# A change to a kernel

A Trainium2 kernel in Tile for eight cores. Each change is traced through the code before it is run; then its result is given, and at the end why.

## The inputs

From the reference program:

~~~python
D_MODEL = 2048
BATCH = 1
SEQ = 256
DEPTH = 1
MIX_WIDTH = D_MODEL
POOL_WINDOWS = (2, 4, 8, 16)
N_POOL_GROUPS = len(POOL_WINDOWS)
POOL_WIDTH = MIX_WIDTH // 2
POOL_GROUP_DIM = POOL_WIDTH // N_POOL_GROUPS
FOURIER_WIDTH = MIX_WIDTH - POOL_WIDTH
N_FOURIER_HEADS = 4
FOURIER_HEAD_DIM = FOURIER_WIDTH // N_FOURIER_HEADS
N_EXPERT_GROUPS = 4
EXPERTS_PER_GROUP = 4
N_EXPERTS = N_EXPERT_GROUPS * EXPERTS_PER_GROUP
TOP_K_IN_GROUP = 2
EXPERT_FF = D_MODEL // 4
RMS_EPS = 1e-6
kernel_name = "hybrid_pool_fourier_hmoe_block"
_drawn_inputs = setup_float32
def setup_float32(seed: int = 0) -> dict:
    key = jax.random.key(0)
    ks = jax.random.split(key, 20)
    f32 = jnp.float32
    nrm = lambda k, shp, fan: jax.random.normal(k, shp, f32) * (fan ** -0.5)
    return {
        "x": jax.random.normal(ks[0], (BATCH, SEQ, D_MODEL), f32),
        "g_mix": 1.0 + 0.02 * jax.random.normal(ks[1], (D_MODEL,), f32),
        "w_in": nrm(ks[2], (D_MODEL, MIX_WIDTH), D_MODEL),
        "w_pool": nrm(ks[3], (N_POOL_GROUPS, POOL_GROUP_DIM, POOL_GROUP_DIM), POOL_GROUP_DIM),
        "pool_scale": 1.0 + 0.02 * jax.random.normal(ks[4], (POOL_WIDTH,), f32),
        "w_fourier": nrm(ks[5], (N_FOURIER_HEADS, FOURIER_HEAD_DIM, FOURIER_HEAD_DIM), FOURIER_HEAD_DIM),
        "w_out": nrm(ks[6], (MIX_WIDTH, D_MODEL), MIX_WIDTH),
        "g_ffn": 1.0 + 0.02 * jax.random.normal(ks[7], (D_MODEL,), f32),
        "w_group_router": nrm(ks[8], (D_MODEL, N_EXPERT_GROUPS), D_MODEL),
        "b_group_router": 0.01 * jax.random.normal(ks[9], (N_EXPERT_GROUPS,), f32),
        "w_expert_router": nrm(ks[10], (D_MODEL, N_EXPERTS), D_MODEL),
        "b_expert_router": 0.01 * jax.random.normal(ks[11], (N_EXPERTS,), f32),
        "w_gate": nrm(ks[12], (N_EXPERTS, D_MODEL, EXPERT_FF), D_MODEL),
        "w_up": nrm(ks[13], (N_EXPERTS, D_MODEL, EXPERT_FF), D_MODEL),
        "w_down": nrm(ks[14], (N_EXPERTS, EXPERT_FF, D_MODEL), EXPERT_FF),
        "g_final": 1.0 + 0.02 * jax.random.normal(ks[15], (D_MODEL,), f32),
    }
def setup_float32(seed=0):
    import zlib
    import numpy as np
    out = dict(_drawn_inputs(seed))
    spreads = {}
    factors = {'g_mix': 3.026,
     'pool_scale': 3.107,
     'g_ffn': 4.738,
     'b_group_router': 8.0,
     'b_expert_router': 15.216,
     'g_final': 7.556}
    for name, (base, spread) in spreads.items():
        noise = np.random.default_rng([zlib.crc32(name.encode()), seed]).standard_normal(out[name].shape)
        drawn = base * np.exp(spread * noise) if base else spread * noise
        out[name] = __import__('jax').numpy.asarray(drawn.astype(out[name].dtype))
    for name, factor in factors.items():
        out[name] = (out[name] * factor).astype(out[name].dtype)
    return out
def setup_inputs():
    return {k: jnp.asarray(v).astype(jnp.bfloat16) for k, v in setup_float32(0).items()}
~~~

## The kernel

This version passes the check below. Parts that the changes do not touch are left out, as marked.

~~~python
import numpy as np
import concourse.bass as bass
from concourse import mybir
from concourse.replica_groups import get_cc_xor_peer_info
F32 = mybir.dt.float32
F16 = mybir.dt.float16
BF = mybir.dt.bfloat16
ALU = mybir.AluOpType
AF = mybir.ActivationFunctionType
AX = mybir.AxisListType
CORES = ("core_a", "core_b", "hbm")
GROUPS = [list(range(8))]
EPS = 1e-6
GCAP = 128
ECAP = 64
NEG = -3.0e38
def input_shard_spec():
    return {
        "w_in": (None, CORES),
        "w_out": (None, CORES),
        "w_pool": (("core_b", "hbm"), None, None),
        "w_fourier": (("core_b", "hbm"), None, None),
# ... lines 23 to 28 left out
    }
def _mix_constants():
    n = 256
    t = np.arange(n)
# ... lines 33 to 35 left out
    token = np.zeros((8, 128, 2, 512), np.float16)
# ... lines 37 to 49 left out
        token[core] = both.reshape(2, 128, 512).transpose(1, 0, 2).astype(np.float16)
    return token
def _core_scalars():
    pack = np.zeros((8, 128, 16), np.float32)
    for core in range(8):
        pack[core, :, 0] = 1.0 if core < 4 else 0.0
        pack[core, :, 1] = 0.0 if core < 4 else 1.0
        pack[core, :, 2] = 256.0 * (core // 2)
        pack[core, :, 4 + core // 2] = 1.0
        for e in range(2):
            pack[core, :, 8 + e] = 2 * (core % 2) + e + 1
    return pack
def kernel(tc, ins, outs):
    nc = tc.nc
    token_c = nc.inline_tensor(_mix_constants().reshape(8 * 128, 1024), name="token_mix")
    core_c = nc.inline_tensor(_core_scalars().reshape(8 * 128, 16), name="core_scalars")
    info = mybir.DependencyInfo(mybir.DependencyClass.Sync, mybir.DependencyReason.DATA)
    with tc.sbuf_pool(name="sb", bufs=1) as sb, tc.psum_pool(name="ps", bufs=2) as ps, tc.manual_schedule():
        _body(tc, nc, ins, outs, token_c, core_c, info, sb, ps)
def _body(tc, nc, ins, outs, token_c, core_c, info, sb, ps):
    V, A, T, P = nc.vector, nc.scalar, nc.tensor, nc.gpsimd
    def bank(tag, dtype=F32):
        return ps.tile([128, 512 if dtype == F32 else 1024], dtype, name="bank" + tag + str(mybir.dt.size(dtype)), tag=tag)
    x_sb = sb.tile([128, 2, 2048], BF, name="x_sb", tag="x_sb")
    w_in = sb.tile([128, 16, 256], BF, name="w_in_sb")
    w_out = sb.tile([128, 16, 256], BF, name="w_out_sb")
    xT = sb.tile([128, 16, 256], BF, name="xT")
    mix_all = sb.tile([128, 8, 2, 256], F16, name="mix_all")
    st_all = sb.tile([128, 8, 50], F32, name="st_all")
    xs_all = sb.tile([128, 8, 256], F16, name="xs_all")
    xr = sb.tile([32, 8, 256], BF, name="xr")
    nudge_all = sb.tile([128, 8, 1], F32, name="nudge_all")
    part_in = [w_in[64 * (d % 2):64 * (d % 2) + 64, 8 * (d // 2):8 * (d // 2) + 8] for d in range(4)]
    fin_all = w_out[:].rearrange("p (r a) b -> p r (a b)", a=2)
    over_in = [xT[64 * (d % 2):64 * (d % 2) + 64, 8 * (d // 2):8 * (d // 2) + 8] for d in range(4)]
    with tc.collective(
        replica_groups=GROUPS, sems=15,
        shared_outs=[mix_all[:], st_all[:], xs_all[:], xr[:], nudge_all[:], w_in[:], w_out[:], xT[:]],
    ) as cc:
        zeros = sb.tile([128, 512], BF, name="zeros")
        V.memset(zeros[:], 0.0)
        epst = sb.tile([128, 1], F32, name="epst")
        V.memset(epst[:], EPS)
        ident = sb.tile([128, 128], BF, name="ident")
        ident16 = sb.tile([128, 128], F16, name="ident16")
        ident32 = sb.tile([128, 128], F32, name="ident32")
        P.memset(ident32[:], 0.0)
        P.affine_select(out=ident32[:], in_=ident32[:], compare_op=ALU.not_equal, fill=1.0, base=0,
                        pattern=[[-1, 128]], channel_multiplier=1)
        V.tensor_copy(ident[:], ident32[:])
        V.tensor_copy(ident16[:], ident32[:])
        def warm(count):
            for _ in range(count):
                T.matmul(bank("G")[:], lhsT=zeros[:, 0:128], rhs=zeros[:], start=True, stop=True)
        warm(7)
        xv = ins["x"][0].rearrange("(p j) d -> p j d", j=2)
        wv = ins["w_in"].rearrange("(k p) c -> p k c", p=128)
        ov = ins["w_out"].rearrange("(k p) c -> p k c", p=128)
        for h in range(2):
            nc.sync.dma_start(out=x_sb[:, h], in_=xv[:, h])
        for h in range(4):
            nc.sync.dma_start(out=w_in[:, 4 * h:4 * h + 4], in_=wv[:, 4 * h:4 * h + 4])
        vecs = sb.tile([18, 128], BF, name="vecs")
        A.dma_start(out=vecs[0:16, :], in_=ins["g_mix"].rearrange("(k p) -> k p", p=128))
        A.dma_start(out=vecs[16:18, :], in_=ins["pool_scale"].rearrange("(k p) -> k p", p=128))
        std = sb.tile([128, 2], F32, name="std")
        A.activation(std[:, 0:1], epst[:], AF.Sqrt)
        pid = nc.sync.partition_id()
        token = sb.tile([128, 2, 512], F16, name="token_sb")
        nc.sync.dma_start(out=token[:].rearrange("p a b -> p (a b)"), in_=token_c[bass.ds(pid * 128, 128), :])
        wf = sb.tile([128, 2, 256], BF, name="wf")
        nc.sync.dma_start(out=wf[:], in_=ins["w_fourier"][0].rearrange("(p k) c -> p k c", k=2))
        wp = sb.tile([128, 2, 256], BF, name="wp")
        nc.sync.dma_start(out=wp[:], in_=ins["w_pool"][0].rearrange("(p k) c -> p k c", k=2))
        core = sb.tile([128, 16], F32, name="core_sb")
        nc.sync.dma_start(out=core[:], in_=core_c[bass.ds(pid * 128, 128), :])
        gB = sb.tile([128, 256], BF, name="gB")
        nc.sync.dma_start(out=gB[:], in_=ins["g_ffn"][bass.ds(pid * 256, 256)].rearrange("(o c) -> o c", o=1).to_broadcast([128, 256]))
        stream = []
        for h in range(4):
            stream.append(nc.sync.dma_start(out=w_out[:, 4 * h:4 * h + 4], in_=ov[:, 4 * h:4 * h + 4]))
        wr = sb.tile([128, 2, 20], BF, name="wr")
        P.dma_start(out=wr[:, :, 0:4], in_=ins["w_group_router"].rearrange("(k p) c -> p k c", p=128))
        P.dma_start(out=wr[:, :, 4:20], in_=ins["w_expert_router"].rearrange("(k p) c -> p k c", p=128))
        bias = sb.tile([128, 20], BF, name="bias")
        P.dma_start(out=bias[:, 0:4], in_=ins["b_group_router"].rearrange("(o c) -> o c", o=1).to_broadcast([128, 4]))
        P.dma_start(out=bias[:, 4:20], in_=ins["b_expert_router"].rearrange("(o c) -> o c", o=1).to_broadcast([128, 16]))
        gf4 = sb.tile([4, 512], BF, name="gf4")
        gv = ins["g_final"].rearrange("(q h d c) -> d q h c", q=2, h=2, d=2)
        for d in range(2):
            P.dma_start(out=gf4[2 * d:2 * d + 2].rearrange("q (h c) -> q h c", h=2), in_=gv[d])
        wg = [sb.tile([128, 16, 512], BF, name=f"wg{e}") for e in range(2)]
        wu = [sb.tile([128, 16, 512], BF, name=f"wu{e}") for e in range(2)]
        wd = [[sb.tile([128, 8, 256], BF, name=f"wd{e}{d}") for d in range(4)] for e in range(2)]
        for e in range(2):
            for dst, src in ((wg[e], ins["w_gate"]), (wu[e], ins["w_up"])):
                v = src[e].rearrange("(k p) f -> p k f", p=128)
                for h in range(8):
                    stream.append(nc.sync.dma_start(out=dst[:, 2 * h:2 * h + 2], in_=v[:, 2 * h:2 * h + 2]))
        vd = [ins["w_down"][e].rearrange("(p k) (q d c) -> p (k q) d c", k=4, q=2, d=4) for e in range(2)]
        for d in range(4):
            for k in range(2):
                for e in range(2):
                    cuts = (4, 6, 8) if (d, k, e) == (3, 1, 1) else (4 * k, 4 * k + 4)
                    for lo, hi in zip(cuts, cuts[1:]):
                        stream.append(nc.sync.dma_start(out=wd[e][d][:, lo:hi], in_=vd[e][:, lo:hi, d, :]))
        for i in range(5, len(stream)):
            tc.add_manual_dep(stream[i].ins, stream[i - 4].ins.name, info, reason="pace the weight stream")
        before = sb.tile([128, 128], BF, name="before")
        P.memset(before[:], 1.0)
        P.affine_select(out=before[:], in_=before[:], compare_op=ALU.is_gt, fill=0.0, base=0,
                        pattern=[[1, 128]], channel_multiplier=-1)
        ones = sb.tile([128, 128], BF, name="ones")
        P.memset(ones[:], 1.0)
        index4 = sb.tile([128, 4], F32, name="index4")
        P.iota(index4[:], pattern=[[1, 4]], base=0, channel_multiplier=0, allow_small_or_imprecise_dtypes=True)
        slots = sb.tile([128, 4, GCAP], F16, name="slots")
        P.iota(slots[:], pattern=[[256, 4], [1, GCAP]], base=0, channel_multiplier=0, allow_small_or_imprecise_dtypes=True)
        goff = sb.tile([128, 2, 4], BF, name="goff")
        P.iota(goff[:], pattern=[[0, 2], [256, 4]], base=0, channel_multiplier=0, allow_small_or_imprecise_dtypes=True)
        wr24 = sb.tile([128, 2, 24], F32, name="wr24")
        P.memset(wr24[:], 0.0)
        bias24 = sb.tile([128, 24], F32, name="bias24")
        P.memset(bias24[:], NEG)
        slot1 = sb.tile([128, ECAP], F16, name="slot1")
        P.iota(slot1[:], pattern=[[1, ECAP]], base=1, channel_multiplier=0, allow_small_or_imprecise_dtypes=True)
        pairs = sb.tile([128, 64], F32, name="pairs")
        P.memset(pairs[:], 1.0)
        P.affine_select(out=pairs[:], in_=pairs[:], compare_op=ALU.is_ge, fill=0.0, base=0,
                        pattern=[[-2, 64]], channel_multiplier=1)
        P.affine_select(out=pairs[:], in_=pairs[:], compare_op=ALU.is_ge, fill=0.0, base=1,
                        pattern=[[2, 64]], channel_multiplier=-1)
        quads = sb.tile([128, 2, 32, 2], F32, name="quads")
        P.tensor_tensor(quads[:].rearrange("p d t q -> p d (t q)")[:, 0].rearrange("p (t q) -> p t q", q=2),
                        pairs[:, 0:32].unsqueeze(2).to_broadcast([128, 32, 2]), pairs[:, 32:64].unsqueeze(2).to_broadcast([128, 32, 2]), ALU.add)
        P.tensor_copy(quads[:, 1], quads[:, 0])
        sel4 = sb.tile([4, 2, 32, 2], BF, name="sel4")
        P.memset(sel4[:], 0.0)
        P.affine_select(out=sel4[:], in_=sel4[:], compare_op=ALU.not_equal, fill=1.0, base=0,
                        pattern=[[-2, 2], [0, 32], [-1, 2]], channel_multiplier=1)
        selr = sb.tile([32, 4, 2, 32, 2], BF, name="selr")
        P.memset(selr[:], 1.0)
        P.affine_select(out=selr[:].rearrange("t i d s q -> t (i d) s q"), in_=selr[:].rearrange("t i d s q -> t (i d) s q"),
                        compare_op=ALU.is_equal, fill=0.0, base=0, pattern=[[0, 8], [-1, 32], [0, 2]], channel_multiplier=1)
# ... lines 194 to 196 left out
        epad = sb.tile([128, 2, 8], F32, name="epad")
        P.memset(epad[:], NEG)
        scratch = sb.tile([128, 2048], BF, name="scratch")
        ss = sb.tile([128, 2], F32, name="ss")
        wing = sb.tile([128, 16, 256], F16, name="wing", tag="wing")
        vt = sb.tile([128, 18], F32, name="vt")
        def transposes(j, h):
            pt = bank("A", BF)
            for k in range(8):
                T.transpose(pt[:, 128 * k:128 * k + 128], x_sb[:, j, 128 * (8 * h + k):128 * (8 * h + k) + 128], ident[:])
            return pt[:].rearrange("p (k t) -> p k t", k=8), xT[:, 8 * h:8 * h + 8, 128 * j:128 * j + 128]
        def scale_w_in(lo, hi):
            for k in range(lo, hi):
                V.tensor_scalar(wing[:, k], w_in[:, k], vt[:, k:k + 1], None, ALU.mult)
        for j in range(2):
            A.activation(scratch[:], x_sb[:, j], AF.Square, accum_out=ss[:, j:j + 1])
        A.activation(std[:], ss[:], AF.Sqrt, bias=epst[:], scale=1.0 / 2048)
        for h in range(2):
            src, dst = transposes(0, h)
            V.tensor_copy(dst, src)
        vp = bank("B", BF)
        T.transpose(vp[:, 0:18], vecs[:], ident[0:18, 0:18])
        V.tensor_copy(vt[:], vp[:, 0:18])
        for h in range(2):
            src, dst = transposes(1, h)
            V.tensor_copy(dst, src)
        scale_w_in(0, 12)
        for k in range(12, 16):
            A.activation(wing[:, k], w_in[:, k], AF.Copy, scale=vt[:, k:k + 1])
        rstd = sb.tile([128, 2], F32, name="rstd")
        V.reciprocal(rstd[:], std[:])
        wfm = sb.tile([128, 2, 256], BF, name="wfm")
        V.tensor_scalar(wfm[:], wf[:], core[:, 1:2], None, ALU.mult)
        out_scale = sb.tile([128, 2], F32, name="out_scale")
        V.tensor_scalar(out_scale[:], vt[:, 16:18], core[:, 0:1], core[:, 1:2], ALU.mult, ALU.add)
        u16 = sb.tile([128, 2, 256], F16, name="u16")
        pu = [bank("B") for _ in range(2)]
        for k in range(16):
            for j in range(2):
                T.matmul(pu[j][:, 0:256], lhsT=xT[:, k, 128 * j:128 * j + 128], rhs=wing[:, k], start=(k == 0), stop=(k == 15))
        V.tensor_scalar(u16[:, 0], pu[0][:, 0:256], rstd[:, 0:1], None, ALU.mult)
        A.activation(u16[:, 1], pu[1][:, 0:256], AF.Copy, scale=rstd[:, 1:2])
        w12 = sb.tile([128, 2, 2, 256], F16, name="w12")
        for which in range(2):
# ... lines 241 to 251 left out
        ab = sb.tile([128, 2, 512], F16, name="ab", tag="ab")
# ... lines 253 to 260 left out
        mixed = sb.tile([128, 2, 256], F16, name="mixed")
# ... lines 262 to 269 left out
        for i in range(2):
            inc = cc.remote_dma_broadcast_einops(mix_all[:, :, i], mixed[:, i], remote_sem=cc.sems[i], repeat="R p t -> S p R t")
            cc.wait_inc(cc.sems[i], inc, acquire=[mix_all[:, :, i]])
        warm(8)
        pid_pe = T.partition_id()
        px = [bank("C") for _ in range(2)]
        x2g = sb.tile([128, 2, 256], F32, name="x2g", tag="x2g")
        x2b = sb.tile([128, 2, 256], BF, name="x2b")
        stats = sb.tile([128, 50], F32, name="stats")
# ... lines 279 to 282 left out
        x2T = sb.tile([128, 4, 128], F32, name="x2T", tag="x2T")
# ... lines 284 to 293 left out
        for j in range(2):
# ... lines 295 to 298 left out
            if j == 0:
                A.copy(dst, pT[:, 0:256])
                for i in range(2):
                    A.activation(scratch[:, 0:256], px[i][:, 0:256], AF.Square, accum_out=stats[:, 48 + i:49 + i])
            else:
                V.tensor_copy(dst, pT[:, 0:256])
        for j in range(2):
            for i in range(2):
                T.matmul(pr[:, 24 * j:24 * j + 24], lhsT=x2T[:, 2 * j + i], rhs=wr24[:, i], start=(i == 0), stop=(i == 1))
        V.tensor_copy(stats[:, 0:48], pr[:, 0:48])
        inc = cc.remote_dma_broadcast_einops(st_all[:], stats[:], remote_sem=cc.sems[2], repeat="R p c -> S p R c")
        cc.wait_inc(cc.sems[2], inc, acquire=[st_all[:]])
        for j in range(2):
            A.copy(x2b[:, j], px[j][:, 0:256])
        inc = cc.remote_dma_broadcast_einops(xr[:], x2b[:], remote_sem=cc.sems[3], rearrange="R (S a) j c -> S (a j) R c")
        cc.wait_inc(cc.sems[3], inc, acquire=[xr[:]])
        warm(16)
        st = sb.tile([128, 50], F32, name="st")
        stv = st_all[:].rearrange("p r c -> p c r")
        V.tensor_reduce(st[:, 48:50], stv[:, 48:50], AX.X, ALU.add)
        std2 = sb.tile([128, 2], F32, name="std2")
        A.activation(std2[:], st[:, 48:50], AF.Sqrt, bias=epst[:], scale=1.0 / 2048)
        V.tensor_reduce(st[:, 0:48], stv[:, 0:48], AX.X, ALU.add)
        rstd2 = sb.tile([128, 2], F32, name="rstd2")
        V.reciprocal(rstd2[:], std2[:])
        h2 = sb.tile([128, 2, 256], F16, name="h2")
        for j in range(2):
            A.activation(h2[:, j], x2g[:, j], AF.Copy, scale=rstd2[:, j:j + 1])
        lg = sb.tile([128, 2, 24], F32, name="lg")
        for j in range(2):
            V.scalar_tensor_tensor(lg[:, j], st[:, 24 * j:24 * j + 24], rstd2[:, j:j + 1], bias24[:], ALU.mult, ALU.add)
        def ranked(values, name):
            top = sb.tile([128, 2, 8], F32, name=name + "_top")
            at = sb.tile([128, 2, 8], mybir.dt.uint32, name=name + "_at")
            for j in range(2):
                V.max(top[:, j], values[:, j])
            for j in range(2):
                V.max_index(at[:, j], top[:, j], values[:, j])
            return top, at
        gtop, gat = ranked(lg[:, :, 0:8], "g")
        ghot = sb.tile([128, 2, 4], BF, name="ghot")
        V.tensor_tensor(ghot[:], index4[:].unsqueeze(1).to_broadcast([128, 2, 4]), gat[:, :, 0:1].to_broadcast([128, 2, 4]), ALU.is_equal)
        sel = sb.tile([128, 2, 4, 4], F32, name="sel")
# ... lines 342 to 348 left out
        sidg = sb.tile([128, 2, 4], F32, name="sidg")
        V.tensor_tensor(sidg[:], pp[:, 0:8].rearrange("p (a b) -> p a b", a=2), ghot[:], ALU.mult)
        sid = sb.tile([128, 2], F32, name="sid")
        V.tensor_reduce(sid[:], sidg[:], AX.X, ALU.add)
        gath = sb.tile([128, 2, 512], F16, name="gath", tag="gath")
        for j in range(2):
            V.tensor_scalar(gath[:, j], slots[:].rearrange("p g s -> p (g s)"), sid[:, j:j + 1], None, ALU.is_equal)
        xs = sb.tile([128, 4, 2, 256], F16, name="xs", tag="xs")
# ... lines 357 to 370 left out
        inc = cc.remote_dma_broadcast_einops(xs_all[:], xs[:].rearrange("p g h c -> p (g h) c"), remote_sem=cc.sems[4],
                                             rearrange="R p S c -> S p R c")
        cc.wait_inc(cc.sems[4], inc, acquire=[xs_all[:]])
        etop, eat = ranked(epad, "e")
        warm(2)
        px3 = [bank("C") for _ in range(2)]
# ... lines 377 to 381 left out
        cg = sb.tile([128, 2, 4], F32, name="cg")
        V.tensor_tensor(cg[:], ghot[:], core[:, 4:8].unsqueeze(1).to_broadcast([128, 2, 4]), ALU.mult)
        ing = sb.tile([128, 2], F32, name="ing")
        V.tensor_reduce(ing[:], cg[:], AX.X, ALU.add)
        which1 = sb.tile([128, 2, 2], F32, name="which1")
        V.tensor_tensor(which1[:], core[:, 8:10].unsqueeze(1).to_broadcast([128, 2, 2]), ing[:].unsqueeze(2).to_broadcast([128, 2, 2]), ALU.mult)
        V.tensor_scalar(which1[:], which1[:], 1.0, None, ALU.subtract)
        hit = sb.tile([128, 2, 2, 2], F32, name="hit")
        V.tensor_tensor(hit[:], eat[:, :, 0:2].unsqueeze(2).to_broadcast([128, 2, 2, 2]),
                        which1[:].unsqueeze(3).to_broadcast([128, 2, 2, 2]), ALU.is_equal)
        mem = sb.tile([128, 2, 2], BF, name="mem")
# ... lines 393 to 396 left out
        mine = sb.tile([128, 2], F32, name="mine")
        V.tensor_scalar(mine[:], sid[:], core[:, 2:3], None, ALU.subtract)
        owng = sb.tile([128, 2, GCAP], F16, name="owng")
        for j in range(2):
            V.tensor_scalar(owng[:, j], slots[:, 0], mine[:, j:j + 1], None, ALU.is_equal)
        pos1 = sb.tile([128, 2, 2], F32, name="pos1")
        V.scalar_tensor_tensor(pos1[:], pe[:, 0:4].rearrange("p (a b) -> p a b", a=2), 1.0, mem[:], ALU.add, ALU.mult)
        own = sb.tile([128, 2, 2, ECAP], F16, name="own")
# ... lines 405 to 411 left out
        g2 = sb.tile([128, 128], F16, name="g2")
        V.tensor_copy(g2[:], pg2[:, 0:128])
        xg = sb.tile([128, 16, 128], F16, name="xg", tag="xg")
# ... lines 415 to 424 left out
        gexp = sb.tile([128, 2, 4], F32, name="gexp")
        V.tensor_tensor(gexp[:], lg[:, :, 0:4], gtop[:, :, 0:1].to_broadcast([128, 2, 4]), ALU.subtract)
        A.activation(gexp[:], gexp[:], AF.Exp)
        ew = sb.tile([128, 2, 2], F32, name="ew")
        V.tensor_tensor(ew[:], etop[:, :, 0:2], etop[:, :, 0:1].to_broadcast([128, 2, 2]), ALU.subtract)
        A.activation(ew[:], ew[:], AF.Exp)
        tiny = sb.tile([128, 1], F32, name="tiny")
        A.activation(tiny[:], epst[:], AF.Silu)
        gsum = sb.tile([128, 2], F32, name="gsum")
        V.tensor_reduce(gsum[:], gexp[:], AX.X, ALU.add)
        esum = sb.tile([128, 2], F32, name="esum")
        V.tensor_reduce(esum[:], ew[:], AX.X, ALU.add)
        den = sb.tile([128, 2], F32, name="den")
        V.tensor_tensor(den[:], esum[:], gsum[:], ALU.mult)
        rden = sb.tile([128, 2], F32, name="rden")
        V.reciprocal(rden[:], den[:])
        V.tensor_tensor(ew[:], ew[:], rden[:].unsqueeze(2).to_broadcast([128, 2, 2]), ALU.mult)
        hw = sb.tile([128, 2, 2, 2], F32, name="hw")
        V.tensor_tensor(hw[:], hit[:], ew[:].unsqueeze(2).to_broadcast([128, 2, 2, 2]), ALU.mult)
        comb = sb.tile([128, 2, 2], F32, name="comb")
        V.tensor_reduce(comb[:], hw[:], AX.X, ALU.add)
        wown = sb.tile([128, 2, 2, ECAP], BF, name="wown")
# ... lines 447 to 449 left out
        hots = sb.tile([128, 2, 4, 2], F32, name="hots")
        V.tensor_tensor(hots[:], index4[:].unsqueeze(1).unsqueeze(3).to_broadcast([128, 2, 4, 2]),
                        eat[:, :, 0:2].unsqueeze(2).to_broadcast([128, 2, 4, 2]), ALU.is_equal)
        hc = sb.tile([128, 2, 4], F32, name="hc")
        V.tensor_reduce(hc[:], hots[:], AX.X, ALU.add)
        full = sb.tile([128, 2, 4, 4], BF, name="full")
        V.tensor_tensor(full[:], ghot[:].unsqueeze(3).to_broadcast([128, 2, 4, 4]), hc[:].unsqueeze(2).to_broadcast([128, 2, 4, 4]), ALU.mult)
        act = sb.tile([128, 4, 2, ECAP], BF, name="act")
        sil = sb.tile([128, 2, 4, ECAP], F32, name="sil")
        cb = sb.tile([128, 2, ECAP], F32, name="cb")
        cnt = sb.tile([128, 1], F32, name="cnt")
        cnti = sb.tile([128, 1], mybir.dt.int32, name="cnti")
        scaT = sb.tile([128, 2, 128], F16, name="scaT")
        gfin = sb.tile([128, 512], F32, name="gfin", tag="x2T")
        def gate_up(e, w, tag):
            acc = bank(tag)
            for k in range(16):
                for f in range(4):
                    T.matmul(acc[:, ECAP * f:ECAP * f + ECAP], lhsT=w[:, k].rearrange("p (a f) -> p f a", f=4)[:, f],
                             rhs=xg[:, k, ECAP * e:ECAP * e + ECAP], start=(k == 0 and f == 0), stop=(k == 15), skip_group_check=True)
            return acc
        def activate(e, up):
            V.tensor_tensor(sil[:, e], sil[:, e], cb[:, e].unsqueeze(1).to_broadcast([128, 4, ECAP]), ALU.mult)
            V.tensor_tensor(act[:, :, e], sil[:, e], up[:, 0:256].rearrange("p (a b) -> p a b", a=4), ALU.mult)
        part = sb.tile([128, 4, 2, 2, 256], BF, name="part", tag="wing")
        ga = gate_up(0, wg[0], "B")
# ... lines 476 to 480 left out
            T.matmul(cbp[:, 0:128], lhsT=ones[:], rhs=wown[:, j].rearrange("p a b -> p (a b)"), start=(j == 0), stop=(j == 1))
        V.tensor_copy(cb[:].rearrange("p a b -> p (a b)"), cbp[:, 0:128])
        A.activation(sil[:, 1].rearrange("p a b -> p (a b)"), ga[:, 0:256], AF.Silu)
        A.activation(tiny[:], epst[:], AF.Sqrt)
        activate(0, up0)
        pst = bank("A", F16)
        for j in range(2):
            T.transpose(pst[:, 128 * j:128 * j + 128], own[:, j].rearrange("p a b -> p (a b)"), ident16[:])
        A.copy(scaT[:].rearrange("p a b -> p (a b)"), pst[:, 0:256])
        pc = bank("A")
        for j in range(2):
# ... lines 492 to 496 left out
        pgf = bank("A")
        T.matmul(pgf[:], lhsT=sel4[:].rearrange("q d a b -> q (d a b)"), rhs=gf4[:], start=True, stop=True)
        A.copy(gfin[:], pgf[:])
        y2 = sb.tile([128, 4, 512], BF, name="y2", tag="x_sb")
        ss3 = sb.tile([128, 2], F32, name="ss3")
        x3g = sb.tile([128, 512], F32, name="x3g")
        def down(d, ks, py):
            for k in ks:
                for e in range(2):
                    T.matmul(py[ECAP * e:ECAP * e + ECAP, :], lhsT=act[:, k, e], rhs=wd[e][d][:, 2 * k:2 * k + 2],
                             start=(k == 0), stop=(k == (1 if d == 3 else 3)))
        def down_tokens(e, ks):
            for j in range(2):
                for k in ks:
                    T.matmul(po[j][:], lhsT=actD[:, e, k - 2, 128 * j:128 * j + 128], rhs=wd[e][3][:, 2 * k:2 * k + 2],
                             start=(e == 0 and k == 2), stop=(e == 1 and k == 3), skip_group_check=True)
        def to_tokens(d, after=None):
            for j in range(2):
                pt = bank("BG"[j])
                T.matmul(pt[:], lhsT=scaT[:, j], rhs=y2[:, d], start=True, stop=True)
                dst = part[:, d, j].rearrange("p a b -> p (a b)")
                if j == 0:
                    V.tensor_copy(dst, pt[:])
                else:
                    A.copy(dst, pt[:])
            exchange(d, part_in, cc.sems[5 + d], 0, 256, after=after)
        def exchange(d, dest, sem, lo, hi, wait=True, after=None):
            inc = cc.remote_dma_broadcast_einops(dest[d][:, :, lo:hi], part[:, d, :, :, lo:hi].rearrange("p j q c -> p (j q) c"), remote_sem=sem,
                                                 rearrange="R (S a) b c -> S (a b) R c")
            if after is not None:
                tc.add_manual_dep(cc.last_trigger.ins, after.ins.name, info, reason="the weights first")
            if wait:
                cc.wait_inc(sem, inc, acquire=[dest[d][:, :, lo:hi]])
            return inc
        def add_parts(d, lo=0, hi=256):
            o = 64 * (d % 2)
            for r in range(8):
                T.matmul(px3[d // 2][o:o + 64, lo:hi], lhsT=ident[o:o + 64, o:o + 64], rhs=part_in[d][:, r, lo:hi],
                         start=False, stop=(r == 7), skip_group_check=True)
        def square_parts(h):
            cols = slice(256 * h, 256 * h + 256)
            A.activation(scratch[:, cols], px3[h][:, 0:256], AF.Square, accum_out=ss3[:, h:h + 1])
            V.tensor_tensor(x3g[:, cols], px3[h][:, 0:256], gfin[:, cols], ALU.mult)
        py = bank("A")
        down(0, range(2), py)
        pat = bank("A", BF)
        for k in range(2, 4):
            T.transpose(pat[:, 128 * k - 256:128 * k - 128], act[:, k].rearrange("p e s -> p (e s)"), ident[:])
        actS = sb.tile([128, 2, 128], BF, name="actS")
        V.tensor_copy(actS[:].rearrange("p k f -> p (k f)"), pat[:, 0:256])
        down(0, range(2, 4), py)
        A.copy(y2[:, 0], py[:])
        py = bank("A")
        down(1, range(2), py)
        to_tokens(0)
        actD = sb.tile([128, 2, 2, 256], BF, name="actD", tag="xs")
        pd = [bank("BG"[e]) for e in range(2)]
        for k in range(2):
            for e in range(2):
                T.matmul(pd[e][:, 256 * k:256 * k + 256], lhsT=actS[64 * e:64 * e + 64, k],
                         rhs=scaT[64 * e:64 * e + 64].rearrange("p j t -> p (j t)"), start=True, stop=True)
        V.tensor_copy(actD[:, 0].rearrange("p k t -> p (k t)"), pd[0][:])
        A.copy(actD[:, 1].rearrange("p k t -> p (k t)"), pd[1][:])
        down(1, range(2, 4), py)
        V.tensor_copy(y2[:, 1], py[:])
        py = bank("A")
        down(2, range(2), py)
        to_tokens(1)
        down(2, range(2, 4), py)
        V.tensor_copy(y2[:, 2], py[:])
        po = [bank("BG"[j]) for j in range(2)]
        to_tokens(2, after=stream[-1])
        py = bank("A")
        down(3, range(2), py)
        A.copy(y2[:, 3], py[:])
        down_tokens(0, range(2, 4))
        for j in range(2):
            T.matmul(po[j][:], lhsT=scaT[:, j], rhs=y2[:, 3], start=False, stop=False, skip_group_check=True)
        down_tokens(1, range(2, 3))
        pair = sb.tile([128, 4, 256], BF, name="pair", tag="gath")
        V.tensor_tensor(pair[:], w_in[:, 0:4], w_in[:, 4:8], ALU.add)
        V.tensor_tensor(pair[:, 0:2], pair[:, 0:2], pair[:, 2:4], ALU.add)
        down_tokens(1, range(3, 4))
        for r in range(2):
            T.matmul(px3[0][:, 0:256], lhsT=ident[:], rhs=pair[:, r], start=False, stop=(r == 1), skip_group_check=True)
        for lo, hi, sem in ((0, 128, 8), (128, 256, 14)):
            V.tensor_copy(part[:, 3, 0, :, lo:hi], po[0][:].rearrange("p (q c) -> p q c", q=2)[:, :, lo:hi])
            A.copy(part[:, 3, 1, :, lo:hi], po[1][:].rearrange("p (q c) -> p q c", q=2)[:, :, lo:hi])
            exchange(3, part_in, cc.sems[sem], lo, hi)
        fin = sb.tile([128, 2, 256], BF, name="fin")
        def finish():
            square_parts(0)
            add_parts(2)
            for lo, hi in ((0, 128), (128, 256)):
                add_parts(3, lo, hi)
            square_parts(1)
            pss = bank("B")
            for m in range(2):
                T.matmul(pss[:, 0:1], lhsT=quads[:].rearrange("p d a b -> p (d a b)"), rhs=ss3[:, m:m + 1], start=(m == 0), stop=(m == 1))
            std3 = sb.tile([128, 1], F32, name="std3")
            A.activation(std3[:], pss[:, 0:1], AF.Sqrt, bias=epst[:], scale=1.0 / 2048)
            rstd3 = sb.tile([128, 1], F32, name="rstd3")
            V.reciprocal(rstd3[:], std3[:])
            V.tensor_scalar(fin[:, 0], x3g[:, 0:256], rstd3[:], None, ALU.mult)
            A.activation(fin[:, 1], x3g[:, 256:512], AF.Copy, scale=rstd3[:])
        count = nc.values_load(cnti[0:1, 0:1], min_val=0, max_val=256)
        with tc.If(count > ECAP, preferred_fallthrough_block=False) as enough:
            over = sb.tile([128, 2, 2], F32, name="over")
            overg = sb.tile([128, 2], F32, name="overg")
            V.tensor_scalar(over[:], pos1[:], float(ECAP), None, ALU.is_gt)
            V.tensor_scalar(overg[:], mine[:], float(GCAP), None, ALU.is_ge)
            V.tensor_tensor(over[:], over[:], overg[:].unsqueeze(2).to_broadcast([128, 2, 2]), ALU.max)
            V.tensor_tensor(over[:], over[:], comb[:], ALU.mult)
            hT = sb.tile([128, 2, 2, 128], F16, name="hT", tag="xs")
            ph = bank("B", F16)
            for i in range(2):
                for j in range(2):
                    T.transpose(ph[:, 128 * (2 * i + j):128 * (2 * i + j) + 128], h2[:, j, 128 * i:128 * i + 128], ident16[:])
            A.copy(hT[:].rearrange("p i j t -> p (i j t)"), ph[:, 0:512])
            inc = cc.remote_dma_broadcast_einops(mix_all[:], hT[:].rearrange("p i j t -> p i (j t)"), remote_sem=cc.sems[10],
                                                 repeat="R p i t -> S p R i t")
            cc.wait_inc(cc.sems[10], inc, acquire=[mix_all[:]])
            actT = sb.tile([128, 2, 4, 2, 128], BF, name="actT", tag="xg")
            silo = sb.tile([128, 512], F32, name="silo", tag="ab")
            acto = sb.tile([128, 512], BF, name="acto", tag="gath")
# ... lines 622 to 635 left out
            for d in range(4):
                for j in range(2):
                    pf = bank("AB"[j])
                    for n in range(8):
                        e, k = divmod(n, 4)
                        T.matmul(pf[:], lhsT=actT[:, e, k, j], rhs=wd[e][d][:, 2 * k:2 * k + 2], start=(n == 0), stop=(n == 7))
                    if j == 0:
                        V.tensor_copy(part[:, d, j].rearrange("p a b -> p (a b)"), pf[:])
                    else:
                        A.copy(part[:, d, j].rearrange("p a b -> p (a b)"), pf[:])
            sent = 0
            for d in range(4):
                sent += exchange(d, over_in, cc.sems[11], 0, 256, wait=False)
            cc.wait_inc(cc.sems[11], sent, acquire=[xT[:]])
            osum = sb.tile([128, 2, 256], F32, name="osum", tag="x2g")
            V.tensor_reduce(osum[:], xT[:].rearrange("p (h r) c -> p h c r", h=2), AX.X, ALU.add)
            osum16 = sb.tile([128, 512], BF, name="osum16")
            V.tensor_copy(osum16[:], osum[:].rearrange("p h c -> p (h c)"))
            for d in range(2):
                T.matmul(px3[d][:, 0:256], lhsT=ident[:], rhs=osum16[:, 256 * d:256 * d + 256], start=False, stop=False, skip_group_check=True)
            A.activation(tiny[:], epst[:], AF.Sqrt)
            finish()
        with enough.Else():
            finish()
        inc = cc.remote_dma_broadcast_einops(nudge_all[:], epst[:], remote_sem=cc.sems[12], repeat="R p c -> S p R c")
        cc.wait_inc(cc.sems[12], inc, acquire=[nudge_all[:]])
        for arm in tc.SwitchCoreId([mybir.EngineType.Pool]):
            rank = arm.logical % 8
            to = get_cc_xor_peer_info(arm.logical, rank, node_id_4=arm.node_id_4)
            for half in range(2):
                cc.remote_dma(fin_all[:, rank, 256 * half:256 * half + 256], fin[:, half], remote_sem=cc.sems[(9, 13)[half]],
                              pid=to.peer_pid, routing_id=to.peer_routing_id, dma_engine_mask=to.peer_dma_mask)
            if rank == 0:
                masks = [get_cc_xor_peer_info(arm.logical + r, r, node_id_4=arm.node_id_4).peer_dma_mask for r in range(8)]
                for half in range(2):
                    cc.wait_inc(cc.sems[(9, 13)[half]], sum(bin(m).count("1") for m in masks), acquire=[fin_all[:, :, 256 * half:256 * half + 256]])
    ov = outs[0][0].rearrange("(r t) (q h d c) -> h d (t q) r c", r=8, q=2, h=2, d=2)
    for half in range(2):
        for d, eng in ((0, nc.sync), (1, nc.scalar)):
            eng.dma_start(out=ov[half, d], in_=fin_all[64 * d:64 * d + 64, :, 256 * half:256 * half + 256])
~~~

## The check

Each version is built for the chip and then run in the instruction-level simulator with its race detector on. The run must end, and the outputs must be finite and agree with the reference within bounds. A version can fail by a data race, a semaphore race, a deadlock, NaN or inf, wrong values, a read of memory that it has not written, or a refusal by the build. The simulator fills memory that was never written with NaN and refuses most reads of bytes that still belong to an earlier tile. Tile gives a tile its slot at its first write; tiles of one tag take their slots in the order in which the code first writes them, while other ready work may be reordered; a deadlock over slots is found when the kernel is built.

## Change 1, to the kernel above

~~~diff
--- before.py
+++ after.py
@@ -83,7 +83,7 @@
     fin_all = w_out[:].rearrange("p (r a) b -> p r (a b)", a=2)
     over_in = [xT[64 * (d % 2):64 * (d % 2) + 64, 8 * (d // 2):8 * (d // 2) + 8] for d in range(4)]
     with tc.collective(
-        replica_groups=GROUPS, sems=15,
+        replica_groups=GROUPS, sems=17,
         shared_outs=[mix_all[:], st_all[:], xs_all[:], xr[:], nudge_all[:], w_in[:], w_out[:], xT[:]],
     ) as cc:
         zeros = sb.tile([128, 512], BF, name="zeros")
@@ -148,11 +148,9 @@
                     stream.append(nc.sync.dma_start(out=dst[:, 2 * h:2 * h + 2], in_=v[:, 2 * h:2 * h + 2]))
         vd = [ins["w_down"][e].rearrange("(p k) (q d c) -> p (k q) d c", k=4, q=2, d=4) for e in range(2)]
         for d in range(4):
-            for k in range(2):
-                for e in range(2):
-                    cuts = (4, 6, 8) if (d, k, e) == (3, 1, 1) else (4 * k, 4 * k + 4)
-                    for lo, hi in zip(cuts, cuts[1:]):
-                        stream.append(nc.sync.dma_start(out=wd[e][d][:, lo:hi], in_=vd[e][:, lo:hi, d, :]))
+            blocks = [(0, 0, 4), (1, 0, 4), (0, 4, 8), (1, 4, 8)] if d < 3 else [(0, 0, 4), (0, 4, 8), (1, 0, 4), (1, 4, 6), (1, 6, 8)]
+            for e, lo, hi in blocks:
+                stream.append(nc.sync.dma_start(out=wd[e][d][:, lo:hi], in_=vd[e][:, lo:hi, d, :]))
         for i in range(5, len(stream)):
             tc.add_manual_dep(stream[i].ins, stream[i - 4].ins.name, info, reason="pace the weight stream")
         before = sb.tile([128, 128], BF, name="before")
@@ -182,6 +180,7 @@
         quads = sb.tile([128, 2, 32, 2], F32, name="quads")
         P.tensor_tensor(quads[:].rearrange("p d t q -> p d (t q)")[:, 0].rearrange("p (t q) -> p t q", q=2),
                         pairs[:, 0:32].unsqueeze(2).to_broadcast([128, 32, 2]), pairs[:, 32:64].unsqueeze(2).to_broadcast([128, 32, 2]), ALU.add)
+        P.tensor_scalar(quads[:, 0], quads[:, 0], 1.0 / 2048, None, ALU.mult)
         P.tensor_copy(quads[:, 1], quads[:, 0])
         sel4 = sb.tile([4, 2, 32, 2], BF, name="sel4")
         P.memset(sel4[:], 0.0)
@@ -500,16 +499,15 @@
         y2 = sb.tile([128, 4, 512], BF, name="y2", tag="x_sb")
         ss3 = sb.tile([128, 2], F32, name="ss3")
         x3g = sb.tile([128, 512], F32, name="x3g")
-        def down(d, ks, py):
+        def down(d, ks, py, experts=(0, 1), last=3):
             for k in ks:
-                for e in range(2):
+                for e in experts:
                     T.matmul(py[ECAP * e:ECAP * e + ECAP, :], lhsT=act[:, k, e], rhs=wd[e][d][:, 2 * k:2 * k + 2],
-                             start=(k == 0), stop=(k == (1 if d == 3 else 3)))
-        def down_tokens(e, ks):
+                             start=(k == 0), stop=(k == last))
+        def down_tokens(k):
             for j in range(2):
-                for k in ks:
-                    T.matmul(po[j][:], lhsT=actD[:, e, k - 2, 128 * j:128 * j + 128], rhs=wd[e][3][:, 2 * k:2 * k + 2],
-                             start=(e == 0 and k == 2), stop=(e == 1 and k == 3), skip_group_check=True)
+                T.matmul(po[j][:], lhsT=actD[:, k - 2, 128 * j:128 * j + 128], rhs=wd[1][3][:, 2 * k:2 * k + 2],
+                         start=(k == 2), stop=(k == 3), skip_group_check=True)
         def to_tokens(d, after=None):
             for j in range(2):
                 pt = bank("BG"[j])
@@ -549,54 +547,51 @@
         py = bank("A")
         down(1, range(2), py)
         to_tokens(0)
-        actD = sb.tile([128, 2, 2, 256], BF, name="actD", tag="xs")
-        pd = [bank("BG"[e]) for e in range(2)]
+        actD = sb.tile([128, 2, 256], BF, name="actD", tag="xs")
+        pd = bank("G")
         for k in range(2):
-            for e in range(2):
-                T.matmul(pd[e][:, 256 * k:256 * k + 256], lhsT=actS[64 * e:64 * e + 64, k],
-                         rhs=scaT[64 * e:64 * e + 64].rearrange("p j t -> p (j t)"), start=True, stop=True)
-        V.tensor_copy(actD[:, 0].rearrange("p k t -> p (k t)"), pd[0][:])
-        A.copy(actD[:, 1].rearrange("p k t -> p (k t)"), pd[1][:])
+            T.matmul(pd[:, 256 * k:256 * k + 256], lhsT=actS[64:128, k],
+                     rhs=scaT[64:128].rearrange("p j t -> p (j t)"), start=True, stop=True)
+        A.copy(actD[:].rearrange("p k t -> p (k t)"), pd[:])
         down(1, range(2, 4), py)
         V.tensor_copy(y2[:, 1], py[:])
         py = bank("A")
         down(2, range(2), py)
-        to_tokens(1)
+        to_tokens(1, after=stream[-1])
         down(2, range(2, 4), py)
         V.tensor_copy(y2[:, 2], py[:])
+        py = bank("A")
+        down(3, range(2), py, experts=(0,))
+        to_tokens(2, after=stream[-1])
         po = [bank("BG"[j]) for j in range(2)]
-        to_tokens(2, after=stream[-1])
-        py = bank("A")
-        down(3, range(2), py)
+        down(3, range(2, 4), py, experts=(0,))
+        down(3, range(2), py, experts=(1,), last=1)
         A.copy(y2[:, 3], py[:])
-        down_tokens(0, range(2, 4))
+        down_tokens(2)
         for j in range(2):
             T.matmul(po[j][:], lhsT=scaT[:, j], rhs=y2[:, 3], start=False, stop=False, skip_group_check=True)
-        down_tokens(1, range(2, 3))
-        pair = sb.tile([128, 4, 256], BF, name="pair", tag="gath")
-        V.tensor_tensor(pair[:], w_in[:, 0:4], w_in[:, 4:8], ALU.add)
-        V.tensor_tensor(pair[:, 0:2], pair[:, 0:2], pair[:, 2:4], ALU.add)
-        down_tokens(1, range(3, 4))
-        for r in range(2):
-            T.matmul(px3[0][:, 0:256], lhsT=ident[:], rhs=pair[:, r], start=False, stop=(r == 1), skip_group_check=True)
+        down_tokens(3)
         for lo, hi, sem in ((0, 128, 8), (128, 256, 14)):
             V.tensor_copy(part[:, 3, 0, :, lo:hi], po[0][:].rearrange("p (q c) -> p q c", q=2)[:, :, lo:hi])
             A.copy(part[:, 3, 1, :, lo:hi], po[1][:].rearrange("p (q c) -> p q c", q=2)[:, :, lo:hi])
             exchange(3, part_in, cc.sems[sem], lo, hi)
+        pair = sb.tile([128, 4, 256], BF, name="pair", tag="gath")
+        V.tensor_tensor(pair[:], w_in[:, 0:4], w_in[:, 4:8], ALU.add)
+        V.tensor_tensor(pair[:, 0:2], pair[:, 0:2], pair[:, 2:4], ALU.add)
         fin = sb.tile([128, 2, 256], BF, name="fin")
         def finish():
+            add_parts(2)
+            for r in range(2):
+                T.matmul(px3[0][:, 0:256], lhsT=ident[:], rhs=pair[:, r], start=False, stop=(r == 1), skip_group_check=True)
             square_parts(0)
-            add_parts(2)
             for lo, hi in ((0, 128), (128, 256)):
                 add_parts(3, lo, hi)
             square_parts(1)
             pss = bank("B")
             for m in range(2):
                 T.matmul(pss[:, 0:1], lhsT=quads[:].rearrange("p d a b -> p (d a b)"), rhs=ss3[:, m:m + 1], start=(m == 0), stop=(m == 1))
-            std3 = sb.tile([128, 1], F32, name="std3")
-            A.activation(std3[:], pss[:, 0:1], AF.Sqrt, bias=epst[:], scale=1.0 / 2048)
             rstd3 = sb.tile([128, 1], F32, name="rstd3")
-            V.reciprocal(rstd3[:], std3[:])
+            V.tensor_scalar(rstd3[:], pss[:, 0:1], EPS, -0.5, ALU.add, ALU.pow)
             V.tensor_scalar(fin[:, 0], x3g[:, 0:256], rstd3[:], None, ALU.mult)
             A.activation(fin[:, 1], x3g[:, 256:512], AF.Copy, scale=rstd3[:])
         count = nc.values_load(cnti[0:1, 0:1], min_val=0, max_val=256)
@@ -653,23 +648,23 @@
             V.tensor_copy(osum16[:], osum[:].rearrange("p h c -> p (h c)"))
             for d in range(2):
                 T.matmul(px3[d][:, 0:256], lhsT=ident[:], rhs=osum16[:, 256 * d:256 * d + 256], start=False, stop=False, skip_group_check=True)
-            A.activation(tiny[:], epst[:], AF.Sqrt)
             finish()
         with enough.Else():
             finish()
         inc = cc.remote_dma_broadcast_einops(nudge_all[:], epst[:], remote_sem=cc.sems[12], repeat="R p c -> S p R c")
         cc.wait_inc(cc.sems[12], inc, acquire=[nudge_all[:]])
+        pieces = [(half, slice(64 * d, 64 * d + 64), (9, 13, 15, 16)[2 * half + d]) for half in range(2) for d in range(2)]
         for arm in tc.SwitchCoreId([mybir.EngineType.Pool]):
             rank = arm.logical % 8
             to = get_cc_xor_peer_info(arm.logical, rank, node_id_4=arm.node_id_4)
-            for half in range(2):
-                cc.remote_dma(fin_all[:, rank, 256 * half:256 * half + 256], fin[:, half], remote_sem=cc.sems[(9, 13)[half]],
+            for half, rows, sem in pieces:
+                cc.remote_dma(fin_all[rows, rank, 256 * half:256 * half + 256], fin[rows, half], remote_sem=cc.sems[sem],
                               pid=to.peer_pid, routing_id=to.peer_routing_id, dma_engine_mask=to.peer_dma_mask)
             if rank == 0:
                 masks = [get_cc_xor_peer_info(arm.logical + r, r, node_id_4=arm.node_id_4).peer_dma_mask for r in range(8)]
-                for half in range(2):
-                    cc.wait_inc(cc.sems[(9, 13)[half]], sum(bin(m).count("1") for m in masks), acquire=[fin_all[:, :, 256 * half:256 * half + 256]])
+                for half, rows, sem in pieces:
+                    cc.wait_inc(cc.sems[sem], sum(bin(m).count("1") for m in masks), acquire=[fin_all[rows, :, 256 * half:256 * half + 256]])
     ov = outs[0][0].rearrange("(r t) (q h d c) -> h d (t q) r c", r=8, q=2, h=2, d=2)
-    for half in range(2):
-        for d, eng in ((0, nc.sync), (1, nc.scalar)):
-            eng.dma_start(out=ov[half, d], in_=fin_all[64 * d:64 * d + 64, :, 256 * half:256 * half + 256])
+    for half, rows, sem in pieces:
+        d = rows.start // 64
+        (nc.sync, nc.scalar)[d].dma_start(out=ov[half, d], in_=fin_all[rows, :, 256 * half:256 * half + 256])
~~~

### Trace

1. Hunks in order.
 - `sems=17`: indices 0 to 16 exist.
 - w_down stream: order of blocks per d; d=3 gets five pieces; `stream`, `wd` touched.
 - `quads[:, 0]` is multiplied by 1/2048 before the copy to `quads[:, 1]`.
 - `down` gains `experts` and `last`; `down_tokens(k)` serves only expert 1.
 - `actD` becomes [128,2,256] (tag "xs"); `pd` is one bank of tag "G".
 - `to_tokens(1)` gains `after=stream[-1]`; `py` for d=3 (tag "A") moves ahead of `to_tokens(2)`; `po` (tags "B","G") moves after it.
 - `pair` (tag "gath") is written after exchange 3; its two matmuls into `px3[0]` move into `finish()`.
 - `rstd3` comes from add and pow; `std3` and one Sqrt on `tiny` go.
 - The final send is split into four `pieces` on sems 9, 13, 15, 16.

2. Semaphores: `(9, 13, 15, 16)[2 * half + d]` gives (0,0)→9, (0,1)→13, (1,0)→15, (1,1)→16. Indices 0-4, 5-7 (`cc.sems[5 + d]` for d=0..2), 8, 10, 11, 12 and 14 serve other traffic, so none is shared. Each piece is sent once by each of eight ranks under one mask, and the wait sums the bits of eight masks, as before per half. The largest index 16 lies inside 17.

3. Stream: for d<3 the blocks are (0,0:4),(1,0:4),(0,4:8),(1,4:8), the old order. For d=3: wd0 0:4, 4:8, then wd1 0:4, 4:6, 6:8. Every one of the 8 rows of both tiles is written once, and the piece count stays 5. Does `after=stream[-1]` on exchange 1 close a cycle? The stream DMAs write `w_out`, `wg`, `wu` and `wd`, each of them an untagged tile with its own slot, and from index 5 on each has a manual dependency on `stream[i - 4]`. Nothing there depends on a remote exchange, so the trigger is merely later.

4. Quads: `quads[:, 0]` is [128,32,2] F32 in SBUF, legal for GpSimd; the copy that follows sees the scaled values. The product 1/2048 is a power of two. Formerly sqrt(s/2048+eps), then reciprocal; now (s/2048+eps)^-0.5 by one VectorE instruction with a single PSUM input `pss[:, 0:1]` and immediates. The value is the same. The deleted Sqrt on `tiny` has no later reader.

5. d=3 products. `down(3, range(2), py, experts=(0,))`: k=0 start, k=1, rows 0:64. Then range(2,4): k=2, k=3 with stop at `last=3`. Expert 1: k=0 start, k=1 stop with `last=1`, rows 64:128. Could expert 1's start clear expert 0's bits? The Trainium skill's PSUM page puts the cleared region at the bank times the 32-partition quadrants written, here quadrants 2 and 3, so rows 0:64 keep theirs. `A.copy(y2[:, 3], py[:])` follows both.
 The remaining k=2,3 of expert 1: `pd[:, 256*k...]` from `actS[64:128, k]` and `scaT[64:128]`, two trips, columns 0:256 and 256:512. The second start clears bits only, and no one accumulates there. `actD[:, k - 2]` is [128,256], indexed 0 then 1; `wd[1][3][:, 4:6]` then `[6:8]`. On `po[j]`: down_tokens(2) start, y2 matmul add, down_tokens(3) stop. All of both experts is counted once.

6. PSUM slots. Tag "G" (2 buffers): pt of to_tokens(0), pd, pt of to_tokens(1), pt of to_tokens(2), po[1]; each earlier one is copied out before the second next is written. Tag "B": pts, then po[0], then `ph` or `pss`. Tag "A": py0, pat, py1, py2, py3; py3 is first written after `V.tensor_copy(y2[:, 2], py[:])`, while py1 was copied out earlier. No wait here points forward.

7. Tag "xs": xs, then actD, then `hT` inside the If. actD's last readers are the matmuls of `down_tokens(3)`, before the If, so hT can take the slot.

8. Tag "gath", bufs=1 by `tc.sbuf_pool(name="sb", bufs=1)`. Holders in code order: `gath`; `pair = sb.tile([128, 4, 256], BF, name="pair", tag="gath")`; and, in the overflow arm, `acto = sb.tile([128, 512], BF, name="acto", tag="gath")`. Who reads pair last? Before the change it was the `rhs=pair[:, r]` matmuls ahead of `po`'s evacuation, hence ahead of `tc.If(count > ECAP...)`, so the slot was free when the arm began. After it, pair is written by the two `V.tensor_tensor` lines before the If, and its matmuls sit in `finish()`.

9. Trip through the arm `enough`: over, hT, exchange on sems[10], then actT, silo, acto, then the left-out lines 622 to 635, then the down products from `actT`, exchange on sems[11], osum, and only then `finish()`, whose matmuls read pair. acto is allocated right before the omitted lines and no printed line later names it, so its first write falls in those lines; they are not shown, but a tile that is never written would have no purpose there. acto's first write needs the single slot, which pair holds until its last reader. That reader stands after acto's use in the same arm.

10. Could the order be relaxed so that pair's matmuls run first? The tensor queue in that arm has the transposes of h2, the `pf` products over `actT`, the `osum16` matmuls and then finish's matmuls, and the kernel runs under `tc.manual_schedule()`. The osum16 matmuls depend on the exchange of `part`, which comes from `actT`; acto [128,512] has the width of one bank and stands between silo and actT by name and size. Moreover nothing in the arm can be interleaved with instructions outside it, so the Else arm's reading gives no help. The release of pair waits for acto's successors and acto waits for pair's release: a cycle, present whether or not the arm runs, since both arms are built.

11. Remaining places. The px3[0] order: in the arm osum16 adds with start=False, then pair adds, then `square_parts(0)` reads; in the Else arm pair adds, then the read. add_parts(2) writes px3[1] rows 0:64, untouched by square_parts(0). pair's reads of `w_in[:, 0:8]` come after the waits on sems 5 and 6 in to_tokens(0) and (1). `fin[rows, half]` and `ov[half, d]` pair up as before, rows 0:64 for d=0. These close.

12. Weighing: the arithmetic, banks, semaphores and stream hold. The one fault is the slot of tag "gath": pair now lives into `finish()`, past acto's first write in the same arm, with one buffer. It does not depend on timing and should be met while the kernel is built, before any simulated value exists. The forecast is a slot deadlock reported by the build.

Verdict before the run: it deadlocks (chance of passing: 4 in 100).

### Result

The version deadlocked.

~~~text
concourse.bass_interp.DeadlockException: Deadlock detected!
Tile acto_1131 (needed by I-1167, InstTensorScalarPtr from kernel.py::626) is waiting for a slot of tag 'gath' of pool 'sb' (bufs=1); all of that tag's slots are held by pair_1095.
If the tiles on a line above must be live at the same time, raise bufs= for their tag or give some of them another tag.
Core 0, ins I-1169, InstMatmult from kernel.py::629 deadlocked waiting for instruction I-1167, InstTensorScalarPtr from kernel.py::626 to complete in instruction I-1169
Core 0, ins I-1170, InstMatmult from kernel.py::629 deadlocked waiting for instruction I-1167, InstTensorScalarPtr from kernel.py::626 to complete in instruction I-1170
Core 0, ins I-1170, InstMatmult from kernel.py::629 deadlocked waiting for instruction I-1169, InstMatmult from kernel.py::629 to start in instruction I-1170
Core 0, ins I-1171, InstMatmult from kernel.py::629 deadlocked waiting for instruction I-1169, InstMatmult from kernel.py::629 to start in instruction I-1171
Core 0, ins I-1172, InstMatmult from kernel.py::629 deadlocked waiting for instructi
~~~

## Trying a fix

Steps 8 to 10 found it: `acto_1131`, first written by I-1167 at line 626, wants the one 'gath' slot that `pair_1095` holds; the message is cut. `pair` needs a slot free through `finish()`; `x_sb` qualifies, since y2's last printed reader precedes `pair`.

~~~diff
--- before.py
+++ after.py
@@ -576,5 +576,5 @@
             A.copy(part[:, 3, 1, :, lo:hi], po[1][:].rearrange("p (q c) -> p q c", q=2)[:, :, lo:hi])
             exchange(3, part_in, cc.sems[sem], lo, hi)
-        pair = sb.tile([128, 4, 256], BF, name="pair", tag="gath")
+        pair = sb.tile([128, 4, 256], BF, name="pair", tag="x_sb")
         V.tensor_tensor(pair[:], w_in[:, 0:4], w_in[:, 4:8], ALU.add)
         V.tensor_tensor(pair[:, 0:2], pair[:, 0:2], pair[:, 2:4], ALU.add)
~~~

`pair` needs 2048 bytes per partition and the `x_sb` slot has 8192, so the total does not grow. The matmuls over `y2[:, 3]` come before the writes of `pair` and wait on nothing of it, so that slot is released. `acto` finds 'gath' free again. The remaining risks are a left-out line that uses `x_sb` in the arm, and a fault hidden so far, for instance in the `pow` or the four-piece send; both seem small. Chance of passing: 87 in 100.

The patched version stopped with an error in the simulator.

~~~text
concourse.bass_interp.WorkerFailure: Worker process crashed during simulation: 1 (exit code 1), 2 (exit code 1), 3 (exit code 1), 4 (exit code 1), 5 (exit code 1), 7 (exit code 1), 8 (exit code 1)
Worker 1 raised NotImplementedError: DVE TensorScalarPtr wait:S[PE_88]>=755 out=[dt.float32@rstd3_1461_set:[[1, 128], [1, 1]]] in=[dt.float32@bankB4_1458_set:[[512, 128], [1, 1]], 0.000001, -0.5] op0=AluOpType.add reverse0=False op1=AluOpType.pow reverse1=False apply_transpose=False is_tensor_scalar_addr=False is_scalar_tensor_tensor=False is_tensor_tensor_scan=False negate_second_output=False  update:S[DVE_88]++1 layer=timed_kernel: pow has no VectorE implementation on trn2 (neuron-cc rejects it); use GpSimd
(The other workers' errors are in this exception's `raised`, and on stderr.)
~~~

### A second try, on top of the first

The first fault is gone: no slot is reported, and a fault that it hid now shows. Worker 1 raises NotImplementedError for a DVE TensorScalarPtr with out `rstd3_1461_set`, input `bankB4_1458_set` and immediates 0.000001 and -0.5: `pow` has no VectorE implementation on trn2. That is `V.tensor_scalar(rstd3[:], pss[:, 0:1], EPS, -0.5, ALU.add, ALU.pow)` in `finish()`; step 4 took it as legal. GpSimd, which the message names, cannot read `pss` in PSUM, so it would need a copy first. A repair can supply the inverse root with operations already proven here: a Sqrt with bias `epst`, then `V.reciprocal`. The sum is already divided, since `quads` carries 1/2048, so the old `scale=1.0 / 2048` must stay out. No other printed line uses `pow`.

~~~diff
--- before.py
+++ after.py
@@ -592,5 +592,7 @@
                 T.matmul(pss[:, 0:1], lhsT=quads[:].rearrange("p d a b -> p (d a b)"), rhs=ss3[:, m:m + 1], start=(m == 0), stop=(m == 1))
             rstd3 = sb.tile([128, 1], F32, name="rstd3")
-            V.tensor_scalar(rstd3[:], pss[:, 0:1], EPS, -0.5, ALU.add, ALU.pow)
+            std3 = sb.tile([128, 1], F32, name="std3")
+            A.activation(std3[:], pss[:, 0:1], AF.Sqrt, bias=epst[:])
+            V.reciprocal(rstd3[:], std3[:])
             V.tensor_scalar(fin[:, 0], x3g[:, 0:256], rstd3[:], None, ALU.mult)
             A.activation(fin[:, 1], x3g[:, 256:512], AF.Copy, scale=rstd3[:])
~~~

The Sqrt and reciprocal ran in the passing version on the same bank column, and the scaled `quads` give s/2048, so the root of s/2048 + EPS comes out as before. `std3` adds one small tile, which the passing version also held. The Sqrt on `tiny` in the arm only preloaded a table and stays out. What remains is a fault behind this one: the four-piece send, its semaphores, or the new order of the d=3 products. Chance of passing: 87 in 100.

The patched version passed the check.

The run confirms both patches together: `pair` in the `x_sb` slot ends the deadlock, and the Sqrt with `V.reciprocal` replaces the refused `pow`. It was not run on a chip. Both faults are cured. Given up is the single VectorE instruction for `rstd3`. Two alternatives were not tried: another tag for `acto`, and a copy of `pss` to SBUF for a GpSimd `pow`. The four-piece send and the reordered d=3 products were never tested alone.

## Why change 1 failed

A slot is freed only after its tile's last access, write or read, and not before an `If` ends when the tile is written before it and used inside it, as `pair` is here; `tc.sbuf_pool(name="sb", bufs=1)` gives each tag one slot. In the passing kernel the `px3[0]` matmuls that read `pair` stood before the `If`, so the slot could be freed before the arm. The change puts them in `finish()`, on the tensor queue behind the matmuls of line 629, which wait for the first write of `acto`; that write waits for the slot of `pair`.

The second fault has its own rule, which the simulator's message states: `pow` is not available to VectorE on trn2. Equal arithmetic does not make an operation legal on an engine. Before the change the ScalarE Sqrt and `V.reciprocal` formed the same value without it.

On a chip. The build stops while the instructions are being ordered, so no program exists and nothing reaches a chip.

The trace in hindsight. The forecast of a slot deadlock was right, and steps 8 to 10 traced its cycle. The trace was incomplete: step 4 checked the value and the operands of the new `rstd3` line but not whether VectorE has `pow`, and step 12 called the slot "The one fault". The first try's run showed the second one.

Step 9 rested on left-out lines: it inferred that `acto`'s first write lies there, and the message settles that. The message also shows matmuls of line 629 waiting for that write, as step 10 needs; that `acto` stands between `silo` and `actT` was inferred from name and size, and the lines that would show it are left out.

The recounts hold: five d=3 pieces before and after, semaphore indices up to 16 in 17. The patched version passed with them.

To carry over. When a change moves a tile's last readers later, into a function called at the end of a conditional arm, list every tile of the same tag first written in between and compare with `bufs`; with one slot, such a write closes a cycle when those readers stand behind work that waits for it, as the `finish()` matmuls do here on the tensor queue. When a change brings in a new operation, check that its engine has it, apart from whether the arithmetic agrees.
